# A change to a kernel

A Trainium2 kernel in raw Bass. Each change is traced through the code before it is run; then its result is given, and at the end why.

## The inputs

From the reference program:

~~~python
D_MODEL = 2048
BATCH = 1
SEQ = 1024
DEPTH = 1
CHUNK = 64
D_MIX = D_MODEL
EPS = 1e-6
A_WIDTH = D_MIX // 4
A_GROUPS = 4
A_GDIM = A_WIDTH // A_GROUPS
A_BLOCK = 128
B_HEAD_DIM = 64
B_HEADS = (D_MIX // 2) // B_HEAD_DIM
B_KV_HEADS = 4
B_GQA = B_HEADS // B_KV_HEADS
B_WIDTH = B_HEADS * B_HEAD_DIM
B_KV_WIDTH = B_KV_HEADS * B_HEAD_DIM
WINDOW = 128
WIN_CHUNKS = WINDOW // CHUNK
BAND = WIN_CHUNKS * CHUNK
C_WIDTH = D_MIX - A_WIDTH - B_WIDTH
POOL_SIZES = (2, 4, 8, 16)
C_GROUPS = 4
C_GDIM = C_WIDTH // C_GROUPS
REL_BUCKETS = 32
REL_MAX_DIST = 128
IN_SIZES = (A_WIDTH, A_WIDTH, A_WIDTH,
            B_WIDTH, B_KV_WIDTH, B_KV_WIDTH, B_WIDTH,
            C_WIDTH, C_WIDTH)
D_IN = A_WIDTH * 3 + B_WIDTH * 2 + B_KV_WIDTH * 2 + C_WIDTH * 2
kernel_name = "hybrid_gmlp_swa_pool_streaming_encoder"
_drawn_inputs = setup_inputs
def setup_inputs(seed: int = 0) -> dict:
    key = jax.random.key(seed)
    ks = jax.random.split(key, 13)
    f32 = jnp.float32
    n = lambda k, shape: jax.random.normal(k, shape, dtype=f32)
    return {
        "x": n(ks[0], (BATCH, SEQ, D_MODEL)),
        "norm_g": 1.0 + 0.1 * n(ks[1], (DEPTH, D_MODEL)),
        "w_in": n(ks[2], (DEPTH, D_MODEL, D_IN)) * D_MODEL ** -0.5,
        "a_ln_g": 1.0 + 0.1 * n(ks[3], (DEPTH, A_WIDTH)),
        "a_ln_b": 0.1 * n(ks[4], (DEPTH, A_WIDTH)),
        "a_w_s": n(ks[5], (DEPTH, A_GROUPS, A_BLOCK, A_BLOCK)) * A_BLOCK ** -0.5,
        "a_b_s": 1.0 + 0.1 * n(ks[6], (DEPTH, A_GROUPS, A_BLOCK)),
        "b_sinks": n(ks[7], (DEPTH, B_HEADS)),
        "rel_bias": 0.5 * n(ks[8], (REL_BUCKETS, B_HEADS)),
        "c_w_pool": n(ks[9], (DEPTH, C_GROUPS, C_GDIM, C_GDIM)) * C_GDIM ** -0.5,
        "c_scale": 1.0 + 0.1 * n(ks[10], (DEPTH, C_WIDTH)),
        "w_out": n(ks[11], (DEPTH, D_MIX, D_MODEL)) * D_MIX ** -0.5,
        "final_g": 1.0 + 0.1 * n(ks[12], (D_MODEL,)),
    }
def setup_inputs(seed=0):
    import zlib
    import numpy as np
    out = dict(_drawn_inputs(seed))
    spreads = {}
    factors = {'a_ln_g': 3.791,
     'a_ln_b': 3.707,
     'a_b_s': 2.991,
     'b_sinks': 33.159,
     'rel_bias': 3.246,
     'c_scale': 2.752}
    for name, (base, spread) in spreads.items():
        noise = np.random.default_rng([zlib.crc32(name.encode()), seed]).standard_normal(out[name].shape)
        drawn = base * np.exp(spread * noise) if base else spread * noise
        out[name] = __import__('jax').numpy.asarray(drawn.astype(out[name].dtype))
    for name, factor in factors.items():
        out[name] = (out[name] * factor).astype(out[name].dtype)
    return out
~~~

## The kernel

This version passes the check below. Parts that the changes do not touch are left out, as marked.

~~~python
import math
from contextlib import ExitStack
import numpy as np
import concourse.bass as bass
from concourse import mybir
ALU = mybir.AluOpType
ACT = mybir.ActivationFunctionType
AX = mybir.AxisListType
F32 = mybir.dt.float32
F32R = mybir.dt.float32r
P = 128
SEQ, D = 1024, 2048
HALVES = 2
HS = SEQ // HALVES
ST = HS // P
KT = D // P
CHUNK = 64
# ... lines 18 to 26 stand in the diff
TOTAL = 2 * GROUPS + 4
N_OUTPUTS = 6
G_LN = G_Q + 4
GW = 2048
# ... lines 31 to 33 left out
T_TILES = 34
M_A, M_C = 8, 12
# ... lines 36 to 41 left out
        return 8 + g - G_UA
    return 16 + (g - G_C) // 2
def is_t(g):
# ... lines 45 to 55 stand in the diff
    end = (G_VA, G_Q, G_OUT + 4, G_OUT + 8, G_OUT + 12, GROUPS)[u]
    if half == 1 and u == N_OUTPUTS - 1:
        last, end = (1, end) if st < 2 else (3, end + 4)
    else:
        last = ST - 1
    if st == last:
        eng.wait_ge(group_done, GROUPS * half + end)
    else:
        eng.wait_ge(bank_done[st], N_OUTPUTS * half + u + 1)
def tile_heads(i):
    return 8 * (i // 4) + i % 4, 8 * (i // 4) + 4 + i % 4
def build(nc, x, x_t, w, norm_g, ln_g, ln_b, w_s, b_s, sinks, rel_bias, one_hot, inv_count, w_pool,
          c_scale, final_g, out):
    table = nc.dram_tensor("rel_table", [CHUNK, HEADS, REL], F32).ap()
    with ExitStack() as ctx:
# ... lines 71 to 74 left out
        def sem(name):
            return ctx.enter_context(nc.semaphore(name))
        op_hi = sb("op_hi", [P, KT, HS], F32R)
        op_lo = sb("op_lo", [P, KT, HS], F32R)
        mix = sb("mix", [P, KT, HS])
        raw = sb("raw", [P, 2, GW])
        w_hi = sb("w_hi", [P, 2, GW], F32R)
        w_lo = sb("w_lo", [P, 2, GW], F32R)
        x_raw = sb("x_raw", [P, 2, HS])
        x_sq = sb("x_sq", [P, 2, HS])
        rstd_row = sb("rstd_row", [P, HS])
        k_hi = sb("k_hi", [P, KV_HEADS, CHUNK + HS], F32R)
        k_lo = sb("k_lo", [P, KV_HEADS, CHUNK + HS], F32R)
# ... lines 88 to 94 left out
        norm_g_sb = sb("norm_g_sb", [P, KT])
        ln_g_sb = sb("ln_g_sb", [P, 512])
        ln_b_sb = sb("ln_b_sb", [P, 512])
        w_s_sb = sb("w_s_sb", [P, 4, P])
        b_s_sb = sb("b_s_sb", [P, 4, P])
        sink_sb = sb("sink_sb", [P, HEADS])
        rel_sb = sb("rel_sb", [REL_BUCKETS, HEADS])
        one_hot_sb = sb("one_hot_sb", [REL_BUCKETS, REL])
        table_sb = sb("table_sb", [HEADS, REL])
        bias = sb("bias", [P, HEADS, P])
        inv_sb = sb("inv_sb", [P, 4, HIST])
        w_pool_sb = sb("w_pool_sb", [P, 4, P])
        c_scale_sb = sb("c_scale_sb", [P, 4])
        final_g_sb = sb("final_g_sb", [P, D])
        ones = sb("ones", [P, P])
# ... lines 110 to 112 left out
        eps_sb = sb("eps_sb", [P, 1])
        root_row = sb("root_row", [P, 4])
        rstd_col = sb("rstd_col", [P, 4])
        root_ln = sb("root_ln", [P, 4])
# ... lines 117 to 124 left out
        ssq = sb("ssq", [P, ST, 4])
        ssq_sum = sb("ssq_sum", [P, ST])
        root_y = sb("root_y", [P, ST])
        rstd_y = sb("rstd_y", [P, ST])
        pre, act = x_raw[:, 0, :], x_sq[:, 0, :]
        k_stage = (q_t, pre)
        residual = [probs, probs_t, q_t, aux]
        T = [psum(f"t_bank{i}") for i in range(2)]
# ... lines 133 to 143 stand in the diff
                                                       sem("x_acc_done"))
        x_read = sem("x_read")
        m_hi_done, m_lo_done = sem("m_hi_done"), sem("m_lo_done")
        consts_loaded, consts_set = sem("consts_loaded"), sem("consts_set")
        table_done, table_copied, table_stored, bias_loaded = (sem("table_done"), sem("table_copied"),
                                                               sem("table_stored"), sem("bias_loaded"))
        stats_done, root_done, rstd_done = sem("stats_done"), sem("root_done"), sem("rstd_done")
        t_evac, v_evac, v_saved, va_evac = sem("t_evac"), sem("v_evac"), sem("v_saved"), sem("va_evac")
        v_ready = sem("v_ready")
        ln_var, ln_root, ln_done = sem("ln_var"), sem("ln_root"), sem("ln_done")
        q_hi_done, q_lo_done, k_hi_done, k_lo_done = (sem("q_hi_done"), sem("q_lo_done"), sem("k_hi_done"),
                                                      sem("k_lo_done"))
        k_saved = sem("k_saved")
        s_ready, shifted, exp_done, p_ready = sem("s_ready"), sem("shifted"), sem("exp_done"), sem("p_ready")
        pt_ready, pt_evac, o_ready, o_evac = sem("pt_ready"), sem("pt_evac"), sem("o_ready"), sem("o_evac")
        gate_fn, gate_used = sem("gate_fn"), sem("gate_used")
        sgu_ready, pool_in, pool_ready = sem("sgu_ready"), sem("pool_in"), sem("pool_ready")
        res_loaded = [sem(f"res_loaded{i}") for i in range(ST)]
        y_evac, y_scaled, y_inverted, ssq_done, ssq_summed, y_root, y_normed, y_stored = (sem("y_evac"), sem("y_scaled"), sem("y_inverted"), sem("ssq_done"), sem("ssq_summed"), sem("y_root"),
                                                        sem("y_normed"), sem("y_stored"))
# ... lines 164 to 166 left out
        def _(sp):
            def store(sp, half, st):
                if half == 0:
                    sp.wait_ge(y_normed, st + 1)
                else:
                    sp.wait_ge(y_normed, ST + 2 * st + 2)
                    sp.wait_ge(y_scaled, st + 1)
                s0 = HS * half + P * st
# ... lines 175 to 214 stand in the diff
                        sp.wait_ge(table_stored, 16)
                        for q0 in (0, CHUNK):
                            sp.dma_start(bias[q0:q0 + CHUNK, :, :],
                                         bass.AP(table.tensor, 127 - CHUNK, [[HEADS * REL - 1, CHUNK], [REL, HEADS], [1, P]])
                                         ).then_inc(bias_loaded, 16)
                    if G_OUT <= g < GROUPS and g % 4 == 1:
                        c = (g - G_OUT) // 4
                        n = 4 * half + c
                        if c == 0:
                            sp.wait_ge(m_lo_done, KT * (half + 1))
# ... lines 225 to 246 left out
        def _(pool):
            settled = [0]
            def settle(ins):
                settled[0] += 1
                ins.then_inc(pool_settled, 1)
                pool.wait_ge(pool_settled, settled[0])
# ... lines 253 to 264 left out
        def _(sc):
            def square_y(half, c, sts=range(ST)):
                for st in sts:
                    n = ST * (4 * half + c) + st
                    sc.wait_ge(y_evac, n + 1)
                    if n >= 1:
                        sc.wait_ge(ssq_done, n)
                    sc.activation(E[1][:], mix[:, 4 * st + c, :], ACT.Square,
                                  accum_out=ssq[:, st, c:c + 1]).then_inc(ssq_done, 1)
            def root_of_y(half):
# ... lines 275 to 305 stand in the diff
                    sc.activation(rstd_row[:], src, ACT.Square).then_inc(x_sq_done, 1)
                else:
# ... lines 308 to 322 stand in the diff
                if n >= 1:
                    sc.wait_ge(s_ready, 2 * n)
                for a in range(2):
                    rows = slice(64 * a, 64 * a + 64)
                    sc.activation(q_stack[rows, a, :], q_t[rows, 0:HS], ACT.Copy).then_inc(q_hi_done, 1)
            def mix_hi(half, kt):
                if kt < 12:
                    sc.wait_ge(x_read, 3 * half + kt // 4 + 1)
                else:
# ... lines 332 to 342 stand in the diff
                    G = GROUPS * half + g
                    if g == G_VA:
                        sc.wait_ge(v_saved, half + 1)
                        for st in range(ST):
                            wait_output(sc, bank_done, group_done, half, 0, st)
                            sc.activation(v[:, st, :], N[st][:, 0:256], ACT.Copy, scale=rstd_col[:, st:st + 1]
                                          ).then_inc(v_evac, 1)
                    if g == G_Q:
                        if half == 1:
                            sc.wait_ge(y_stored, 16 * ST)
                        for st in range(ST):
                            wait_output(sc, bank_done, group_done, half, 1, st)
                            sc.activation(mix[:, M_A:M_A + 4, P * st:P * st + P],
                                          N[st][:].rearrange("p (j d) -> p j d", j=4), ACT.Gelu,
                                          scale=rstd_col[:, st:st + 1]).then_inc(va_evac, 1)
                    if 2 <= G + 1 < TOTAL:
                        split_hi(G + 1)
# ... lines 360 to 370 stand in the diff
                        sc.activation(root_ln[:], mean_var[:, :, 1], ACT.Sqrt, bias=eps_sb[:]
                                      ).then_inc(ln_root, 1)
                    if g >= 1 and is_gate(g - 1):
                        n = GATES * half + gate_index(g - 1)
                        sc.wait_ge(t_evac, T_TILES * half + t_index(g - 1) + 1)
                        if n >= 1:
                            sc.wait_ge(gate_used, n)
                        if g - 1 < G_UA:
                            sc.activation(act[:, 0:HS], pre[:, 0:HS], ACT.Tanh, scale=0.5).then_inc(gate_fn, 1)
# ... lines 380 to 387 stand in the diff
                    if 0 <= n < PIECES:
                        m = PIECES * half + n
                        sc.wait_ge(pt_ready, m + 1)
                        if m >= 1:
                            sc.wait_ge(o_ready, m)
                        sc.activation(probs_t[:, 0:512], PT_bank[:], ACT.Copy).then_inc(pt_evac, 1)
# ... lines 394 to 402 left out
                    if g == G_OUT:
                        mix_hi(half, KT - 1)
                    if G_OUT + 4 <= g < GROUPS and g % 4 == 0:
                        square_y(half, (g - G_OUT) // 4 - 1)
                    if half == 1 and g == 0:
                        square_y(0, 3)
# ... lines 409 to 420 stand in the diff
            def settle(ins):
# ... lines 422 to 431 stand in the diff
                src = mix[:, kt, :] if half == 0 else x_raw[:, kt % 2, :]
                ve.wait_ge(x_hi_done, KT * half + kt + 1)
                ve.scalar_tensor_tensor(out=op_lo[:, kt, :], in0=src, scalar=norm_g_sb[:, kt:kt + 1],
                                        in1=op_hi[:, kt, :].bitcast(F32), op0=ALU.mult, op1=ALU.subtract
                                        ).then_inc(x_lo_done, 1)
            def mix_lo(half, kt):
                ve.wait_ge(m_hi_done, KT * half + kt + 1)
                ve.tensor_tensor(op_lo[:, kt, :], mix[:, kt, :], op_hi[:, kt, :].bitcast(F32), ALU.subtract
                                 ).then_inc(m_lo_done, 1)
            def take(half, g, dst):
                ve.tensor_tensor(dst, T[t_index(g) % 2][:], rstd_row[:], ALU.mult).then_inc(t_evac, 1)
                ve.wait_ge(t_evac, T_TILES * half + t_index(g) + 1)
            def gate_ready(half, g):
                ve.wait_ge(gate_fn, GATES * half + gate_index(g) + 1)
            def softmax_scores(half, n):
# ... lines 447 to 450 left out
                for c in range(2):
                    rows = slice(64 * c, 64 * c + 64)
                    for a in range(2):
                        last = ve.scalar_tensor_tensor(
# ... lines 455 to 464 left out
                settle(ve.tensor_reduce(row_max[:], scores, AX.X, ALU.max))
                settle(ve.tensor_tensor(row_max[:].rearrange("p (h t) -> p h t", h=2),
                                        row_max[:].rearrange("p (h t) -> p h t", h=2), sink4, ALU.max))
                ve.tensor_tensor(sink_d[:].rearrange("p (h t) -> p h t", h=2), sink4,
                                 row_max[:].rearrange("p (h t) -> p h t", h=2), ALU.subtract
# ... lines 470 to 485 stand in the diff
                    own, other = slice(64 * a, 64 * a + 64), slice(64 - 64 * a, 128 - 64 * a)
                    ve.tensor_tensor(q_stack[other, a, :], q_t[own, 0:HS], q_stack[own, a, :].bitcast(F32),
                                     ALU.subtract).then_inc(q_lo_done, 1)
# ... lines 489 to 504 left out
            def pool_means(half, j):
                window = POOLS[j]
                bufs, src = (probs_t, q_t), probs
                for m in range(j + 1):
                    lo, by, dst = 2 ** (m + 1) - 1, 2 ** m, bufs[m % 2]
# ... lines 510 to 512 left out
                last = ve.scalar_tensor_tensor(out=aux[:, HIST:HIST + HS], in0=src[:, HIST:HIST + HS],
                                               scalar=1.0 / window, in1=probs[:, HIST:HIST + HS],
                                               op0=ALU.mult, op1=ALU.subtract)
                if half == 0:
                    settle(last)
                    settle(ve.tensor_tensor(head_sum[:], src[:, HIST:2 * HIST], inv_sb[:, j, :], ALU.mult))
                    last = ve.tensor_tensor(aux[:, HIST:2 * HIST], head_sum[:], probs[:, HIST:2 * HIST],
                                            ALU.subtract)
                last.then_inc(pool_in, 1)
            def take_y(half, c, sts=range(ST)):
                for st in sts:
                    wait_output(ve, bank_done, group_done, half, 2 + c, st)
                    ve.wait_ge(res_loaded[st], 16 * (4 * half + c + 1))
                    ve.tensor_tensor(mix[:, 4 * st + c, :], N[st][:], residual[st][:, 0:512], ALU.add
                                     ).then_inc(y_evac, 1)
# ... lines 528 to 530 left out
            def norm_y(st):
                if st == 0:
                    ve.wait_ge(y_root, 1)
                    ve.reciprocal(rstd_y[:], root_y[:]).then_inc(y_inverted, 1)
                    ve.wait_ge(y_inverted, 1)
                row = mix[:, 4 * st:4 * st + 4, :].rearrange("p c d -> p (c d)")
                ve.scalar_tensor_tensor(out=row, in0=row, scalar=rstd_y[:, st:st + 1], in1=final_g_sb[:],
                                        op0=ALU.mult, op1=ALU.mult).then_inc(y_normed, 1)
            def weigh_y(c):
                ve.wait_ge(ssq_done, 16 + 4 * c + 4)
# ... lines 541 to 572 stand in the diff
                    if G_OUT + 4 <= g < GROUPS and g % 4 == 0:
                        take_y(half, (g - G_OUT) // 4 - 1)
# ... lines 575 to 583 stand in the diff
                        sum_ssq()
                    if half == 1 and 1 <= g <= ST:
# ... lines 586 to 610 stand in the diff
                        ve.tensor_copy(v_prev[0:64, 1:ST, :], v[64:128, 0:ST - 1, :]).then_inc(v_ready, 1)
                    if g == G_Q:
                        for st in range(ST):
# ... lines 614 to 656 left out
                    if h >= 0 and is_gate(h):
# ... lines 658 to 679 left out
                        else:
                            j = (h - G_C) // 2
                            ve.wait_ge(pool_ready, 4 * half + j + 1)
                            ve.scalar_tensor_tensor(out=mix[:, M_C + j, :], in0=E[1][:],
                                                    scalar=c_scale_sb[:, j:j + 1], in1=act[:, 0:HS],
                                                    op0=ALU.mult, op1=ALU.mult).then_inc(gate_used, 1)
# ... lines 686 to 688 left out
                    if g == G_OUT - 1:
                        for kt in range(KT - 1):
                            mix_lo(half, kt)
                    if g == G_OUT:
                        mix_lo(half, KT - 1)
# ... lines 694 to 700 stand in the diff
                return part[:, slot, at:at + n]
            def three(psum_out, stat, mov, first, last):
# ... lines 703 to 715 stand in the diff
                    mm = three(bank[:], (w_tile(w_hi, G % 2, at, P), w_tile(w_lo, G % 2, at, P)),
# ... lines 717 to 723 stand in the diff
                if n >= 2:
                    pe.wait_ge(t_evac, n - 1)
# ... lines 726 to 738 stand in the diff
                    if k % (len(kts) // 2) == 0:
                        split_ready(G, k // (len(kts) // 2))
                    if g >= G_OUT and g < G_OUT + 4:
                        pe.wait_ge(m_lo_done, KT * half + kt + 1)
                    for st in sts:
                        pos = slice(P * st, P * st + P)
                        if kt == 0:
                            n_free(half, g, st)
                        mm = three(N[st][:, 0:width], (op_hi[:, kt, pos], op_lo[:, kt, pos]),
                                   (w_tile(w_hi, G % 2, width * k, width), w_tile(w_lo, G % 2, width * k, width)),
# ... lines 749 to 754 stand in the diff
                    pe.wait_ge(y_evac, ST * 3 + st + 1)
                if g == G_VA:
                    pe.wait_ge(v_evac, ST * half + st + 1)
# ... lines 758 to 762 left out
            def scores(half, n):
# ... lines 764 to 770 left out
                for a in range(2):
                    for tl in range(2):
                        q0 = P * (2 * tp + tl)
                        for part in (k_hi, k_lo):
                            mm = pe.matmul(S_bank[a][:, WINDOW * tl:WINDOW * tl + WINDOW], q_stack[:, a, q0:q0 + P],
# ... lines 776 to 778 left out
            def transpose(half, n):
# ... lines 780 to 783 left out
                for b in range(4):
                    mm = pe.transpose(PT_bank[:, P * b:P * b + P], probs[:, P * b:P * b + P], ident[:])
                mm.then_inc(pt_ready, 1)
            def values(half, n):
# ... lines 788 to 793 left out
                for tl in range(2):
                    st = 2 * tp + tl
                    for a in range(2):
                        kv = 2 * (i // 4) + a
                        d, at = slice(64 * kv, 64 * kv + 64), (2 * a + tl) * P
                        for c, vals in enumerate((v_prev, v)):
                            mm = pe.matmul(O_bank[64 * a:64 * a + 64, P * tl + 64 * c:P * tl + 64 * c + 64],
                                           vals[:, st, d], probs_t[:, at + 64 * c:at + 64 * c + 64],
                                           start=True, stop=True)
                mm.then_inc(o_ready, 1)
            for half in range(HALVES):
# ... lines 805 to 815 stand in the diff
                        t_tile(half, g)
                    elif g < G_VA:
                        n_group(half, g, 256, range(8 * (g - G_V), 8 * (g - G_V) + 8))
                    elif g < G_Q:
                        n_group(half, g, 512, range(4 * (g - G_VA), 4 * (g - G_VA) + 4))
                    else:
                        k0 = 4 * ((g - G_OUT) % 4)
# ... lines 823 to 836 stand in the diff
                        values(half, g - SLOT_PV)
                    if 0 <= g - SLOT_PT < PIECES:
# ... lines 839 to 841 left out
                    if G_UA <= g < G_GA:
# ... lines 843 to 846 left out
                        for st in range(ST):
                            mm = pe.matmul(E[0][:, P * st:P * st + P], mix[:, M_A + j, P * st:P * st + P],
# ... lines 849 to 867 left out
    def rows(m, at, width):
        part = m[:, at:at + width].reshape(KT, P, width).transpose(1, 0, 2)
        n = GW // width
        return part.reshape(P, KT // n, GW).transpose(1, 0, 2)
    span = lambda a, n: np.arange(a, a + n)
    pair = lambda base, i: np.concatenate([span(base + DH * h, DH) for h in tile_heads(i)])
    parts = [tile(span(2560 + P * p, P)) for p in range(2)]
# ... lines 875 to 885 left out
    return np.ascontiguousarray(np.concatenate(parts, axis=0))
# ... lines 887 to 889 left out
    (x, norm_g, w_in, a_ln_g, a_ln_b, a_w_s, a_b_s, b_sinks, rel_bias, c_w_pool, c_scale, w_out, final_g) = (
        np.asarray(a) for a in (x, norm_g, w_in, a_ln_g, a_ln_b, a_w_s, a_b_s, b_sinks, rel_bias, c_w_pool,
                                c_scale, w_out, final_g))
    heads = np.array([h for i in range(8) for h in tile_heads(i)])
    one_hot = (t5_bucket(np.arange(REL) - 127)[None, :] == np.arange(REL_BUCKETS)[:, None]).astype(np.float32)
# ... lines 895 to 919 left out
~~~

## The check

Each version is built for the chip and then run in the instruction-level simulator with its race detector on. The run must end, and the outputs must be finite and agree with the reference within bounds. A version can fail by a data race, a semaphore race, a deadlock, NaN or inf, wrong values, a read of memory that it has not written, or a refusal by the build. The simulator fills memory that was never written with NaN and refuses most reads of bytes that still belong to an earlier tile. The race detector takes semaphore waits and drains, with what follows from them, as order. Queue order serves between TensorE's matmuls and transposes, except in the row-tile case below; on another engine it does not order a compute instruction's write after an earlier compute instruction's read, whatever the distance. It also counts as data races, when nothing orders them, two engines on one PSUM bank and 32-partition quadrant, reads included; two matmuls from different row tiles of one tiling mode into one bank and quadrant; and two Pool instructions in which different Q7 cores both read or both write the same 16 partitions, the cores being counted from each operand's start partition. A wait on an engine's compute instruction covers its earlier compute instructions. Most reads of SBUF or PSUM bytes last written under another tensor's name are refused, padding included.

## Change 1, to the kernel above

~~~diff
--- before.py
+++ after.py
@@ -18,9 +18,11 @@
 HEADS, KV_HEADS, DH = 16, 4, 64
 EPS = 1e-6
 REL_BUCKETS, REL_MAX_DIST = 32, 128
+COLS = 256
 REL = 192
 WINDOW = 3 * CHUNK
 POOLS = (2, 4, 8, 16)
+SQUARES_LAG = 6
 HIST = 16
 G_K, G_V, G_VA, G_Q, G_UA, G_GA, G_C, G_OUT, GROUPS = 0, 2, 4, 8, 24, 28, 32, 40, 56
 G_LAST = GROUPS - 4
@@ -45,11 +47,15 @@
     return g < G_V or G_Q <= g < G_OUT
 def is_gate(g):
     return (G_Q <= g < G_UA and g % 2 == 1) or G_UA <= g < G_C or (G_C <= g < G_OUT and g % 2 == 1)
-def split_index(G, sub):
-    return 2 * sub + G if G < 2 else 2 * G + sub
-def wait_loaded(eng, raw_loaded, first_loaded, G, sub):
+def split_parts(G):
+    return 4 if G < 2 else 2
+def split_index(G, part):
+    return 2 * part + G if G < 2 else 2 * (G - 2) + 8 + part
+def x_load(kt):
+    return kt if kt < 4 else 4 + (kt - 4) // 2
+def wait_loaded(eng, raw_loaded, first_loaded, G, part):
     if G < 2:
-        eng.wait_ge(first_loaded[2 * G + sub], 16)
+        eng.wait_ge(first_loaded[4 * G + part], 16)
     else:
         eng.wait_ge(raw_loaded[G % 2], 16 * (G // 2))
 def wait_output(eng, bank_done, group_done, half, u, st):
@@ -133,11 +139,12 @@
         N = [psum(f"n_bank{i}") for i in range(4)]
         E = [psum(f"e_bank{i}") for i in range(2)]
         S_bank, PT_bank, O_bank = (N[0], N[3]), N[1], N[2]
+        act_warm = sem("act_warm")
         raw_loaded = [sem(f"raw_loaded{i}") for i in range(2)]
-        first_loaded = [sem(f"first_loaded{i}") for i in range(4)]
+        first_loaded = [sem(f"first_loaded{i}") for i in range(8)]
         hi_done, lo_done, group_done = sem("hi_done"), sem("lo_done"), sem("group_done")
         norm_g_loaded = sem("norm_g_loaded")
-        x_loaded = [sem(f"x_loaded{i}") for i in range(KT // 2)]
+        x_loaded = [sem(f"x_loaded{i}") for i in range(x_load(KT - 1) + 1)]
         x_raw_loaded = [sem(f"x_raw_loaded{i}") for i in range(2)]
         bank_done = [sem(f"bank_done{i}") for i in range(ST)]
         x_hi_done, x_lo_done, x_sq_done, x_acc_done = (sem("x_hi_done"), sem("x_lo_done"), sem("x_sq_done"),
@@ -175,40 +182,43 @@
                 sp.dma_start(out[s0:s0 + P, :], mix[:, 4 * st:4 * st + 4, :].rearrange("p c d -> p (c d)")
                              ).then_inc(y_stored, 16)
             def load_group(G):
-                sp.wait_ge(lo_done, max(2 * (G - 1), 4))
+                sp.wait_ge(lo_done, split_index(G - 2, split_parts(G - 2) - 1) + 1)
                 g = G % GROUPS if G < 2 * GROUPS else G % GROUPS + G_LAST
                 sp.dma_start(raw[:, G % 2, :], w[g]).then_inc(raw_loaded[G % 2], 16)
-            def load_first(G, sub):
-                sp.dma_start(raw[:, G, 1024 * sub:1024 * sub + 1024], w[G, :, 1024 * sub:1024 * sub + 1024]
-                             ).then_inc(first_loaded[2 * G + sub], 16)
-            def load_x(a):
-                sp.dma_start(mix[:, 2 * a:2 * a + 2, :].rearrange("p k s -> p (k s)"),
-                             x_t[0, a // 2, :, 1024 * (a % 2):1024 * (a % 2) + 1024]).then_inc(x_loaded[a], 16)
-            sp.dma_start(norm_g_sb[:], norm_g).then_inc(norm_g_loaded, 16)
-            load_first(0, 0)
-            for a in range(KT // 4):
-                load_x(a)
-            load_first(1, 0)
-            for a in range(KT // 4, KT // 2):
-                load_x(a)
-            load_first(0, 1)
-            load_first(1, 1)
+            def load_first(G, part):
+                sp.dma_start(raw[:, G, 512 * part:512 * part + 512], w[G, :, 512 * part:512 * part + 512]
+                             ).then_inc(first_loaded[4 * G + part], 16)
+            def load_x(kt, n):
+                sp.dma_start(mix[:, kt:kt + n, :].rearrange("p k s -> p (k s)"),
+                             x_t[0, kt // 4, :, HS * (kt % 4):HS * (kt % 4 + n)]).then_inc(x_loaded[x_load(kt)], 16)
             def rows(a, n):
                 return bass.AP(a.tensor, 0, [[0, P], [1, n]])
-            for dst, src in ((rel_sb[:], rel_bias), (one_hot_sb[:], one_hot), (sink_sb[:], rows(sinks, HEADS)),
-                             (ln_g_sb[:], rows(ln_g, 512)), (ln_b_sb[:], rows(ln_b, 512)),
-                             (w_s_sb[:].rearrange("p g i -> p (g i)"), w_s),
-                             (b_s_sb[:].rearrange("p g i -> p (g i)"), rows(b_s, 512)),
-                             (inv_sb[:].rearrange("p g i -> p (g i)"), rows(inv_count, 4 * HIST)),
-                             (w_pool_sb[:].rearrange("p g i -> p (g i)"), w_pool), (c_scale_sb[:], c_scale),
-                             (final_g_sb[:], rows(final_g, D))):
-                sp.dma_start(dst, src).then_inc(consts_loaded, 16)
+            def load_constants():
+                for dst, src in ((rel_sb[:], rel_bias), (one_hot_sb[:], one_hot), (sink_sb[:], rows(sinks, HEADS)),
+                                 (ln_g_sb[:], rows(ln_g, 512)), (ln_b_sb[:], rows(ln_b, 512)),
+                                 (w_s_sb[:].rearrange("p g i -> p (g i)"), w_s),
+                                 (b_s_sb[:].rearrange("p g i -> p (g i)"), rows(b_s, 512)),
+                                 (inv_sb[:].rearrange("p g i -> p (g i)"), rows(inv_count, 4 * HIST)),
+                                 (w_pool_sb[:].rearrange("p g i -> p (g i)"), w_pool), (c_scale_sb[:], c_scale),
+                                 (final_g_sb[:], rows(final_g, D))):
+                    sp.dma_start(dst, src).then_inc(consts_loaded, 16)
+            load_first(0, 0)
+            sp.dma_start(norm_g_sb[:], norm_g).then_inc(norm_g_loaded, 16)
+            for part in range(4):
+                if part > 0:
+                    load_first(0, part)
+                n = 1 if part == 0 else 2
+                for kt in range(4 * part, 4 * part + 4, n):
+                    load_x(kt, n)
+                load_first(1, part)
             for half in range(HALVES):
                 for g in range(GROUPS + 4 * half):
                     G = GROUPS * half + g
                     if G + 2 < TOTAL:
                         load_group(G + 2)
-                    if half == 0 and g == 2:
+                    if half == 0 and g == 1:
+                        load_constants()
+                    if half == 0 and g == G_VA:
                         sp.wait_ge(table_copied, 1)
                         sp.dma_start(table.rearrange("q h r -> h q r"),
                                      table_sb[:].unsqueeze(1).broadcast_to([HEADS, CHUNK, REL])).then_inc(table_stored, 16)
@@ -275,31 +285,34 @@
                 sc.wait_ge(ssq_summed, half + 1)
                 sc.activation(root_y[:], ssq_sum[:], ACT.Sqrt, bias=eps_sb[:], scale=1.0 / D
                               ).then_inc(y_root, 1)
-            def finish_pair(p):
-                two = slice(2 * p, 2 * p + 2)
-                sc.wait_ge(ssq_summed, 2 + p)
-                sc.activation(root_y[:, two], ssq_sum[:, two], ACT.Sqrt, bias=eps_sb[:], scale=1.0 / D
+            def finish(st):
+                col = slice(st, st + 1)
+                sc.wait_ge(ssq_summed, 2 + st)
+                sc.activation(root_y[:, col], ssq_sum[:, col], ACT.Sqrt, bias=eps_sb[:], scale=1.0 / D
                               ).then_inc(y_root, 1)
-                sc.wait_ge(y_inverted, 2 + p)
-                for st in range(2 * p, 2 * p + 2):
-                    row = mix[:, 4 * st:4 * st + 2, :].rearrange("p c d -> p (c d)")
-                    sc.activation(row, row, ACT.Copy, scale=rstd_y[:, st:st + 1]).then_inc(y_scaled, 1)
-            def split_hi(G, subs=(0, 1)):
-                for sub in subs:
-                    wait_loaded(sc, raw_loaded, first_loaded, G, sub)
+                sc.wait_ge(y_inverted, 2 + st)
+                row = mix[:, 4 * st:4 * st + 2, :].rearrange("p c d -> p (c d)")
+                sc.activation(row, row, ACT.Copy, scale=rstd_y[:, col]).then_inc(y_scaled, 1)
+            def split_hi(G, parts=(0, 1)):
+                for part in parts:
+                    wait_loaded(sc, raw_loaded, first_loaded, G, part)
                     if G >= 2:
                         sc.wait_ge(group_done, G - 1)
-                    part = slice(1024 * sub, 1024 * sub + 1024)
+                    width = GW // split_parts(G)
+                    part = slice(width * part, width * part + width)
                     sc.activation(w_hi[:, G % 2, part], raw[:, G % 2, part], ACT.Copy).then_inc(hi_done, 1)
+            def x_tile(half, kt):
+                return mix[:, kt, :] if half == 0 else x_raw[:, kt % 2, :]
             def x_hi(half, kt):
-                src = mix[:, kt, :] if half == 0 else x_raw[:, kt % 2, :]
                 if half == 0:
-                    sc.wait_ge(x_loaded[kt // 2], 16)
+                    sc.wait_ge(x_loaded[x_load(kt)], 16)
                 else:
                     sc.wait_ge(x_raw_loaded[kt % 2], 16 * (kt // 2 + 1))
                     sc.wait_ge(group_done, G_LAST + kt // 4 + 1)
-                sc.activation(op_hi[:, kt, :], src, ACT.Copy, scale=norm_g_sb[:, kt:kt + 1]
+                sc.activation(op_hi[:, kt, :], x_tile(half, kt), ACT.Copy, scale=norm_g_sb[:, kt:kt + 1]
                               ).then_inc(x_hi_done, 1)
+            def x_square(half, kt):
+                src = x_tile(half, kt)
                 if kt == 0:
                     if half == 1:
                         sc.wait_ge(t_evac, T_TILES)
@@ -308,15 +321,14 @@
                     if kt >= 3:
                         sc.wait_ge(x_acc_done, (KT - 1) * half + kt - 2)
                     sc.activation(x_sq[:, kt % 2, :], src, ACT.Square).then_inc(x_sq_done, 1)
-            def k_tile_hi(half):
+            def k_tile_hi(half, pair):
                 if half == 1:
                     sc.wait_ge(k_saved, 2)
-                for pair in range(2):
-                    sc.wait_ge(t_evac, T_TILES * half + pair + 1)
-                    for a in range(2):
-                        for to in (a, 1 - a):
-                            sc.activation(k_hi[64 * to:64 * to + 64, 2 * pair + a, CHUNK:CHUNK + HS],
-                                          k_stage[pair][64 * a:64 * a + 64, 0:HS], ACT.Copy).then_inc(k_hi_done, 1)
+                sc.wait_ge(t_evac, T_TILES * half + pair + 1)
+                for a in range(2):
+                    for to in (a, 1 - a):
+                        sc.activation(k_hi[64 * to:64 * to + 64, 2 * pair + a, CHUNK:CHUNK + HS],
+                                      k_stage[pair][64 * a:64 * a + 64, 0:HS], ACT.Copy).then_inc(k_hi_done, 1)
             def q_tile_hi(half, i):
                 n = 8 * half + i
                 sc.wait_ge(t_evac, T_TILES * half + t_index(G_Q + 2 * i) + 1)
@@ -332,11 +344,17 @@
                     sc.wait_ge(group_done, GROUPS * half + G_OUT)
                 sc.wait_ge(gate_used, GATES * (half + 1) - (1 if kt < KT - 1 else 0))
                 sc.activation(op_hi[:, kt, :], mix[:, kt, :], ACT.Copy).then_inc(m_hi_done, 1)
-            sc.wait_ge(norm_g_loaded, 16)
-            for G, sub, kts in ((0, 0, range(8)), (1, 0, range(8, KT)), (0, 1, ()), (1, 1, ())):
-                split_hi(G, (sub,))
-                for kt in kts:
+            sc.wait_ge(consts_set, 1)
+            sc.activation(root_ln[:], ones[:, 0:4], ACT.Copy).then_inc(act_warm, 1)
+            for part in range(4):
+                split_hi(0, (part,))
+                if part == 0:
+                    sc.wait_ge(norm_g_loaded, 16)
+                for kt in range(4 * part, 4 * part + 4):
                     x_hi(0, kt)
+                    if kt >= SQUARES_LAG:
+                        x_square(0, kt - SQUARES_LAG)
+                split_hi(1, (part,))
             sc.wait_ge(consts_set, 3)
             for half in range(HALVES):
                 for g in range(GROUPS + 4 * half):
@@ -360,11 +378,15 @@
                     if half == 1 and g == 0:
                         for kt in range(12, KT):
                             x_hi(1, kt)
+                            x_square(1, kt)
+                    if half == 0 and g == 1:
+                        for kt in range(KT - SQUARES_LAG, KT):
+                            x_square(0, kt)
                     if g == G_V + 1:
                         sc.wait_ge(stats_done, half + 1)
-                        sc.activation(rstd_row[:], E[0][:], ACT.Sqrt, bias=eps_sb[:], scale=1.0 / D
+                        sc.activation(root_row[:], E[0][:, COLS:COLS + ST], ACT.Sqrt, bias=eps_sb[:], scale=1.0 / D
                                       ).then_inc(root_done, 1)
-                        sc.activation(root_row[:], E[1][:, 0:4], ACT.Sqrt, bias=eps_sb[:], scale=1.0 / D
+                        sc.activation(rstd_row[:], E[1][:], ACT.Sqrt, bias=eps_sb[:], scale=1.0 / D
                                       ).then_inc(root_done, 1)
                     if g == G_LN - 1:
                         sc.wait_ge(ln_var, half + 1)
@@ -380,8 +402,8 @@
                         else:
                             sc.activation(act[:, 0:HS], pre[:, 0:HS], ACT.Gelu if g - 1 < G_GA else ACT.Silu
                                           ).then_inc(gate_fn, 1)
-                    if g == G_V + 1:
-                        k_tile_hi(half)
+                    if g in (G_VA, G_VA + 1):
+                        k_tile_hi(half, g - G_VA)
                     if G_Q <= g - 1 < G_UA and (g - 1 - G_Q) % 2 == 0:
                         q_tile_hi(half, (g - 1 - G_Q) // 2)
                     n = g - 1 - SLOT_PT
@@ -409,12 +431,16 @@
                         root_of_y(0)
                     if half == 1 and g == GROUPS:
                         square_y(1, 3, range(2))
-                        finish_pair(0)
+                    if half == 1 and g == GROUPS + 1:
+                        for st in range(2):
+                            finish(st)
                     if half == 0 and g > G_LAST:
                         for kt in range(4 * (g - G_LAST - 1), 4 * (g - G_LAST)):
                             x_hi(1, kt)
-            square_y(1, 3, range(2, ST))
-            finish_pair(1)
+                            x_square(1, kt)
+            for st in range(2, ST):
+                square_y(1, 3, (st,))
+                finish(st)
         @block.vector
         def _(ve):
             settled = [0]
@@ -422,10 +448,11 @@
                 settled[0] += 1
                 ins.then_inc(dve_settled, 1)
                 ve.wait_ge(dve_settled, settled[0])
-            def split_lo(G, subs=(0, 1)):
-                for sub in subs:
-                    ve.wait_ge(hi_done, split_index(G, sub) + 1)
-                    part = slice(1024 * sub, 1024 * sub + 1024)
+            def split_lo(G, parts=(0, 1)):
+                for part in parts:
+                    ve.wait_ge(hi_done, split_index(G, part) + 1)
+                    width = GW // split_parts(G)
+                    part = slice(width * part, width * part + width)
                     ve.tensor_tensor(w_lo[:, G % 2, part], raw[:, G % 2, part], w_hi[:, G % 2, part].bitcast(F32),
                                      ALU.subtract).then_inc(lo_done, 1)
             def x_lo(half, kt):
@@ -470,16 +497,15 @@
                                  ).then_inc(shifted, 1)
                 ve.tensor_tensor(scores, scores, row_max[:].unsqueeze(2).broadcast_to([P, 4, P]),
                                  ALU.subtract).then_inc(shifted, 1)
-            def k_tile_lo(half):
-                for pair in range(2):
-                    for a in range(2):
-                        own = slice(64 * a, 64 * a + 64)
-                        ve.wait_ge(k_hi_done, 8 * half + 4 * pair + 2 * a + 1)
-                        for to in (a, 1 - a):
-                            ve.tensor_tensor(k_lo[64 * to:64 * to + 64, 2 * pair + a, CHUNK:CHUNK + HS],
-                                             k_stage[pair][own, 0:HS],
-                                             k_hi[own, 2 * pair + a, CHUNK:CHUNK + HS].bitcast(F32),
-                                             ALU.subtract).then_inc(k_lo_done, 1)
+            def k_tile_lo(half, pair):
+                for a in range(2):
+                    own = slice(64 * a, 64 * a + 64)
+                    ve.wait_ge(k_hi_done, 8 * half + 4 * pair + 2 * a + 1)
+                    for to in (a, 1 - a):
+                        ve.tensor_tensor(k_lo[64 * to:64 * to + 64, 2 * pair + a, CHUNK:CHUNK + HS],
+                                         k_stage[pair][own, 0:HS],
+                                         k_hi[own, 2 * pair + a, CHUNK:CHUNK + HS].bitcast(F32),
+                                         ALU.subtract).then_inc(k_lo_done, 1)
             def q_tile_lo(half, i):
                 for a in range(2):
                     ve.wait_ge(q_hi_done, 16 * half + 2 * i + a + 1)
@@ -541,32 +567,30 @@
                 for st in range(ST):
                     tile = mix[:, 4 * st + c, :]
                     settle(ve.tensor_tensor(tile, tile, final_g_sb[:, 512 * c:512 * c + 512], ALU.mult))
-            def finish_pair(p):
-                two = slice(2 * p, 2 * p + 2)
-                take_y(1, 3, range(2 * p, 2 * p + 2))
-                ve.wait_ge(ssq_done, 30 + 2 * p)
-                ve.tensor_reduce(ssq_sum[:, two], ssq[:, two, :], AX.X, ALU.add).then_inc(ssq_summed, 1)
-                ve.wait_ge(y_root, 2 + p)
-                ve.reciprocal(rstd_y[:, two], root_y[:, two]).then_inc(y_inverted, 1)
-                ve.wait_ge(y_inverted, 2 + p)
-                for st in range(2 * p, 2 * p + 2):
-                    tile = mix[:, 4 * st + 2, :]
-                    ve.tensor_scalar(tile, tile, rstd_y[:, st:st + 1], None, ALU.mult).then_inc(y_normed, 1)
-                    tile = mix[:, 4 * st + 3, :]
-                    ve.scalar_tensor_tensor(out=tile, in0=tile, scalar=rstd_y[:, st:st + 1],
-                                            in1=final_g_sb[:, 1536:2048], op0=ALU.mult, op1=ALU.mult
-                                            ).then_inc(y_normed, 1)
-            ve.wait_ge(norm_g_loaded, 16)
-            for G, sub, kts in ((0, 0, range(8)), (1, 0, range(8, KT)), (0, 1, ()), (1, 1, ())):
-                split_lo(G, (sub,))
-                for kt in kts:
-                    x_lo(0, kt)
+            def finish_sum(st):
+                ve.wait_ge(ssq_done, 29 + st)
+                ve.tensor_reduce(ssq_sum[:, st:st + 1], ssq[:, st, :], AX.X, ALU.add).then_inc(ssq_summed, 1)
+            def finish(st):
+                ve.wait_ge(y_root, 2 + st)
+                ve.reciprocal(rstd_y[:, st:st + 1], root_y[:, st:st + 1]).then_inc(y_inverted, 1)
+                ve.wait_ge(y_inverted, 2 + st)
+                tile = mix[:, 4 * st + 2, :]
+                ve.tensor_scalar(tile, tile, rstd_y[:, st:st + 1], None, ALU.mult).then_inc(y_normed, 1)
+                tile = mix[:, 4 * st + 3, :]
+                ve.scalar_tensor_tensor(out=tile, in0=tile, scalar=rstd_y[:, st:st + 1],
+                                        in1=final_g_sb[:, 1536:2048], op0=ALU.mult, op1=ALU.mult
+                                        ).then_inc(y_normed, 1)
             ve.memset(k_hi[:, :, 0:CHUNK].bitcast(F32), 0.0)
             ve.memset(k_lo[:, :, 0:CHUNK].bitcast(F32), 0.0)
             ve.memset(v_prev[:], 0.0)
             settle(ve.memset(hist[:], 0.0))
-            ve.wait_ge(consts_loaded, 16 * 11)
-            settle(ve.memset(w_s_sb[64:128, :, 0:64], 0.0))
+            for part in range(4):
+                split_lo(0, (part,))
+                if part == 0:
+                    ve.wait_ge(norm_g_loaded, 16)
+                for kt in range(4 * part, 4 * part + 4):
+                    x_lo(0, kt)
+                split_lo(1, (part,))
             for half in range(HALVES):
                 for g in range(GROUPS + 4 * half):
                     G = GROUPS * half + g
@@ -575,9 +599,15 @@
                     if half == 1 and g == 0:
                         take_y(0, 3)
                     if half == 1 and g == GROUPS:
-                        finish_pair(0)
+                        take_y(1, 3, range(2))
                     if 2 <= G + 1 < TOTAL:
                         split_lo(G + 1)
+                    if half == 1 and g == GROUPS:
+                        for st in range(2):
+                            finish_sum(st)
+                    if half == 1 and g == GROUPS + 1:
+                        for st in range(2):
+                            finish(st)
                     if half == 1 and g == 0:
                         for kt in range(12, KT):
                             x_lo(1, kt)
@@ -586,25 +616,28 @@
                         norm_y(g - 1)
                     if half == 1 and g in (G_OUT + 6, G_OUT + 10, G_OUT + 14):
                         weigh_y((g - G_OUT - 6) // 4)
-                    if g == 1 and half == 0:
+                    if g == G_V + 1 and half == 0:
                         ve.wait_ge(table_done, 1)
                         ve.tensor_copy(table_sb[:], E[0][0:HEADS, 0:REL]).then_inc(table_copied, 1)
+                        ve.wait_ge(consts_loaded, 16 * 11)
+                        settle(ve.memset(w_s_sb[64:128, :, 0:64], 0.0))
                     if g == 1 and half == 1:
                         for part in (k_hi, k_lo):
                             ve.tensor_copy(part[:, :, 0:CHUNK], part[:, :, HS:HS + CHUNK].bitcast(F32)
                                            ).then_inc(k_saved, 1)
                     if g == G_V + 1:
+                        ve.wait_ge(root_done, 2 * half + 1)
+                        ve.reciprocal(rstd_col[:], root_row[:]).then_inc(rstd_done, 1)
                         ve.wait_ge(root_done, 2 * half + 2)
                         ve.reciprocal(rstd_row[:], rstd_row[:]).then_inc(rstd_done, 1)
-                        ve.reciprocal(rstd_col[:], root_row[:]).then_inc(rstd_done, 1)
                         ve.wait_ge(rstd_done, 2 * half + 2)
-                        for pair in range(2):
-                            take(half, pair, k_stage[pair][:, 0:HS])
                         if half == 1:
                             ve.tensor_copy(v_prev[0:64, 0, :], v[64:128, ST - 1, :]).then_inc(v_saved, 1)
                         else:
                             ve.memset(v_prev[0:64, 0, :], 0.0).then_inc(v_saved, 1)
-                        k_tile_lo(half)
+                    if g in (G_VA, G_VA + 1):
+                        take(half, g - G_VA, k_stage[g - G_VA][:, 0:HS])
+                        k_tile_lo(half, g - G_VA)
                     if g == G_VA:
                         ve.wait_ge(v_evac, ST * (half + 1))
                         ve.tensor_copy(v_prev[64:128, :, :], v[0:64, :, :]).then_inc(v_ready, 1)
@@ -694,7 +727,10 @@
                     if half == 0 and g > G_LAST:
                         for kt in range(4 * (g - G_LAST - 1), 4 * (g - G_LAST)):
                             x_lo(1, kt)
-            finish_pair(1)
+            for st in range(2, ST):
+                take_y(1, 3, (st,))
+                finish_sum(st)
+                finish(st)
         @block.tensor
         def _(pe):
             def w_tile(part, slot, at, n):
@@ -703,13 +739,14 @@
                 pe.matmul(psum_out, stat[0], mov[0], start=first, stop=False)
                 pe.matmul(psum_out, stat[0], mov[1], start=False, stop=False)
                 return pe.matmul(psum_out, stat[1], mov[0], start=False, stop=last)
-            def split_ready(G, s):
-                pe.wait_ge(lo_done, split_index(G, s) + 1)
-            def t_products(half, g, sub):
+            def split_ready(G, part):
+                pe.wait_ge(lo_done, split_index(G, part) + 1)
+            def t_products(half, g, part):
                 G = GROUPS * half + g
                 bank = T[t_index(g) % 2]
-                split_ready(G, sub)
-                for kt in range(8 * sub, 8 * sub + 8):
+                split_ready(G, part)
+                n = KT // split_parts(G)
+                for kt in range(n * part, n * part + n):
                     if g == 0:
                         pe.wait_ge(x_lo_done, KT * half + kt + 1)
                     at = P * kt
@@ -717,7 +754,7 @@
                                (op_hi[:, kt, :], op_lo[:, kt, :]), kt == 0, kt == KT - 1)
                     if g == G_OUT - 1 and kt % 4 == 3 and kt < KT - 1:
                         mm.then_inc(x_read, 1)
-                if sub == 1:
+                if part == split_parts(G) - 1:
                     mm.then_inc(group_done, 1)
             def t_free(half, g):
                 n = T_TILES * half + t_index(g)
@@ -726,13 +763,13 @@
             def k_tiles(half):
                 t_free(half, 0)
                 t_free(half, 1)
-                for sub in range(2):
+                for part in range(split_parts(GROUPS * half)):
                     for g in range(2):
-                        t_products(half, g, sub)
+                        t_products(half, g, part)
             def t_tile(half, g):
                 t_free(half, g)
-                for sub in range(2):
-                    t_products(half, g, sub)
+                for part in range(2):
+                    t_products(half, g, part)
             def n_group(half, g, width, kts, sts=range(ST)):
                 G = GROUPS * half + g
                 for k, kt in enumerate(kts):
@@ -749,6 +786,21 @@
                                    kt == 0, kt == KT - 1)
                         if kt == KT - 1 and st != sts[-1]:
                             mm.then_inc(bank_done[st], 1)
+                mm.then_inc(group_done, 1)
+            def last_groups():
+                g = GROUPS + 2
+                for st in (2, 3):
+                    for k in range(8):
+                        G, kt, at = GROUPS + g + k // 4, 8 + k, 512 * (k % 4)
+                        if k % 2 == 0:
+                            split_ready(G, k % 4 // 2)
+                        pos = slice(P * st, P * st + P)
+                        mm = three(N[st][:], (op_hi[:, kt, pos], op_lo[:, kt, pos]),
+                                   (w_tile(w_hi, G % 2, at, 512), w_tile(w_lo, G % 2, at, 512)), False, kt == KT - 1)
+                        if st == 3 and k == 3:
+                            mm.then_inc(group_done, 1)
+                    if st == 2:
+                        mm.then_inc(bank_done[st], 1)
                 mm.then_inc(group_done, 1)
             def n_free(half, g, st):
                 if g == G_V and half == 1:
@@ -805,11 +857,6 @@
                 for g in range(GROUPS + 4 * half):
                     if g == 0:
                         k_tiles(half)
-                        if half == 0:
-                            pe.wait_ge(consts_set, 3)
-                            pe.wait_ge(consts_loaded, 16 * 11)
-                            pe.matmul(E[0][0:HEADS, 0:REL], rel_sb[:], one_hot_sb[:], start=True, stop=True
-                                      ).then_inc(table_done, 1)
                     elif g == 1:
                         pass
                     elif is_t(g):
@@ -823,14 +870,20 @@
                         sts = range(ST)
                         if half == 1 and g >= G_LAST:
                             sts = range(2) if g < GROUPS else range(2, ST)
-                        n_group(half, g, 512, range(k0, k0 + 4), sts)
+                        if g < GROUPS + 2:
+                            n_group(half, g, 512, range(k0, k0 + 4), sts)
+                        elif g == GROUPS + 2:
+                            last_groups()
                     if g == 2:
                         pe.wait_ge(x_acc_done, (KT - 1) * (half + 1))
                         if half == 0:
-                            pe.wait_ge(table_copied, 1)
-                        pe.matmul(E[0][:], ones[:], rstd_row[:], start=True, stop=True)
+                            pe.wait_ge(consts_set, 3)
+                            pe.wait_ge(consts_loaded, 16 * 11)
+                            pe.matmul(E[0][0:HEADS, 0:REL], rel_sb[:], one_hot_sb[:], start=True, stop=True
+                                      ).then_inc(table_done, 1)
+                        pe.matmul(E[1][:], ones[:], rstd_row[:], start=True, stop=True)
                         for st in range(ST):
-                            mm = pe.matmul(E[1][:, st:st + 1], rstd_row[:, P * st:P * st + P], ones[:, 0:1],
+                            mm = pe.matmul(E[0][:, COLS + st:COLS + st + 1], rstd_row[:, P * st:P * st + P], ones[:, 0:1],
                                            start=True, stop=True)
                         mm.then_inc(stats_done, 1)
                     if 0 <= g - SLOT_PV < PIECES:
~~~

### Trace

1. Hunks in order.
- Constants `COLS = 256`, `SQUARES_LAG = 6`.
- `split_parts`, `split_index`, `x_load`: groups 0 and 1 split into four 512-column parts.
- Semaphores: `act_warm`, 8 `first_loaded`, 10 `x_loaded`.
- SP: new `lo_done` target, load order, constants at g=1, table store at `G_VA`.
- ACT: `finish(st)`, `split_hi` widths, `x_square` split off, `k_tile_hi` per pair.
- ACT prologue: warm copy `ones` to `root_ln`, lagged squares.
- ACT loop: roots read `E[0][:, 256:260]` and `E[1]`; `k_tile_hi` at g=4,5; tail.
- DVE: `split_lo`, `k_tile_lo`, `finish_sum`, `finish`, prologue, table copy at g=3, reciprocals swapped, `take` at g=4,5.
- PE: `t_products` parts, `last_groups` (N[2], N[3]), table matmul moved to g=2, stats banks swapped.

2. Split counts. ACT increments `hi_done` in the order (0,0),(1,0),(0,1),(1,1),...,(1,3): `2*part+G` gives 0..7. G=2 gives 8,9; G=115 gives 234,235. DVE's order is the same. `load_group(2)` waits for `split_index(0,3)+1 = 7`, `load_group(3)` for 8, `load_group(4)` for 10; each is the last `w_lo` part that reads that `raw` slot. In `t_products`, `group_done` rises once per group, at `part == split_parts(G) - 1`. For half 1, `split_parts(56)` = 2, n = 8. The counts agree.

3. x loads. kt 0..3 go to semaphores 0..3 singly; pairs (4,5)..(14,15) go to 4..9, and `x_load(15)` = 9. Columns `HS*(kt%4)` to `HS*(kt%4+n)` stay within 2048. Every semaphore has one DMA. Each `x_square` follows its own `x_hi` on ACT, whose wait covers the load. `x_sq_done` order stays 0..15. The accumulation lines are left out.

4. Progress in the opening. SP g=0 needs `lo_done` 7, g=1 needs 8, then constants are issued. PE g=2 finishes its `n_group` (needs `split_lo(2)` at DVE g=1, `split_hi(2)` at ACT g=1), then waits `x_acc_done` 15. Squares 10..15 sit at ACT g=1 after `split_hi(2)`, which needs load 2, issued at SP g=0, and `group_done` 1. `consts_loaded` 176 comes from SP without a further wait. No cycle here.

5. Progress at g=3..5. ACT g=3: `split_hi(4)` needs `group_done` 3, given in PE g=2; SP issued load 4 at g=2 on `lo_done` 10. The roots follow. DVE g=3 sets `v_saved`. ACT g=4 waits it, evacuates `v`, does `split_hi(5)`, then `k_tile_hi(0)` waits `t_evac` 1. DVE g=4 does `split_lo(5)` and then `take`. SP g=4 issues load 6 on `lo_done` 14 (DVE g=3), then waits `table_copied` (DVE g=3). All targets are reachable.

6. Bank E[0] in half 0. The Trainium skill, "PSUM — Partial Sum Buffer", states that two engines on one bank and quadrant collide even at disjoint columns and even when both read. The accesses at g=2 and g=3:
- PE g=2: `pe.matmul(E[0][0:HEADS, 0:REL], ...).then_inc(table_done, 1)`, partitions 0..15, quadrant 0.
- PE g=2, later: four `pe.matmul(E[0][:, COLS + st:COLS + st + 1], ...)`, all 128 partitions, then `stats_done`.
- ACT g=3: `sc.activation(root_row[:], E[0][:, COLS:COLS + ST], ...)` after `stats_done`.
- DVE g=3: `ve.tensor_copy(table_sb[:], E[0][0:HEADS, 0:REL])` after `ve.wait_ge(table_done, 1)`.

7. Is the DVE copy ordered after PE's column matmuls? `table_done` fires before them, and PE's `pe.wait_ge(table_copied, 1)` is removed. DVE's earlier work at g=3 matters: `if 2 <= G + 1 < TOTAL: split_lo(G + 1)` comes first. `split_lo(4)` waits `hi_done` 13 and 14, from ACT's `split_hi(4)`, which waits `group_done` 3. That increment is on the last matmul of `n_group` at g=2, issued before the table and stats matmuls. So that chain covers nothing in the `if g == 2` block. The printed lines give DVE no path to `stats_done` before the copy.

8. Is the copy ordered against ACT's root read? ACT g=3 runs `split_hi(4)` before the `if g == G_V + 1` block, so `hi_done` 14 precedes the read of E[0]. DVE's `ve.wait_ge(root_done, 2 * half + 1)` stands after the copy, the `consts_loaded` wait and the memset. ACT waits only on `stats_done`; PE does not wait `table_copied`, so no order exists the other way. Only SP waits on `table_copied`. The lines between `x_lo(1, kt)` and the copy are the half-1 blocks `sum_ssq`, `norm_y`, `weigh_y`; one context line there is not printed and belongs to the `sum_ssq()` condition. In the old code the stats matmul into E[0] waited for `table_copied`. Now DVE's read of E[0] quadrant 0 is unordered against both the PE writes at columns 256..259 and ACT's read of them: a bank conflict.

9. Values in E[0]. Each `start=True` clears written-bits and leaves data; nothing accumulates there, so table columns 0..191 survive. E[1] is read by ACT only after `stats_done`, and `rstd_row` is overwritten after the matmuls that read it.

10. Warm copy. `ones[:, 0:4]` is read after `consts_set` 1; which Pool write gives that first increment is left out. The later write of `root_ln` at `G_LN - 1` is on the same engine behind `ln_var`; `act_warm` is never waited on in the printed lines, but DVE's waits on later ACT increments cover it.

11. Squares against the overwrite of `mix`. Squares 10..15 read `mix` at ACT g=1; the Gelu write to `mix[:, 8:12]` at g=8 follows waits on PE, which waited `x_acc_done` 15. In half 1 `x_square(1, kt)` directly follows `x_hi`, as before.

12. T banks. `take` for pairs 0,1 now at g=4,5; PE reuses T at g=8 through `t_free` with `t_evac` n-1, so order holds. DVE's own `rstd_done` wait at g=3 covers `rstd_row`.

13. Tail. `last_groups`: G=114 for k 0..3, 115 for k 4..7, kt 8..15, slots 0 and 1. `bank_done[2]` rises once, `group_done` twice, reaching 116 = 56+60, which `wait_output` asks for st=3. `finish_sum(st)` waits `ssq_done` 29+st: n = 4*7+st, and n+1 gives 29..32. `ssq_summed`, `y_root`, `y_inverted` reach 2+st; stores wait `y_normed` 6,8,10,12. ACT `finish(0)` at g=57 follows `split_hi(114)`; DVE's `finish_sum` came at g=56. `split_hi(115)` at g=58 needs `group_done` 114 from PE g=57. The tail runs through.

14. Weighing. Counts and progress hold in steps 2 to 5 and 13. New operands are legal, and space is unchanged apart from seven more semaphores. The conflict of steps 7 and 8 arises at g=2..3 of half 0 and has no ordering wait on any schedule. The forecast is a data race on PSUM bank E[0], quadrant 0, between DVE's table copy and the PE writes or the ACT read at columns 256..259.

Verdict before the run: it fails with a data race (chance of passing: 4 in 100).

### Result

The version failed with a data race.

~~~text
PsumBankConflict: PSUM bank conflict (core 0): DVE READ(e_bank0) and the earlier PE WRITE(e_bank0) both use PSUM bank 6, partitions 0-31, and nothing orders them: the earlier instruction is PE instruction #198 and engine DVE is only synchronized with PE instructions through #193.
Prior Instruction I-4368 :  PE Matmult out=[dt.float32@e_bank0_set+259:[[512, 128], [1, 1]]] in=[dt.float32@ones_set:[[128, 128], [1, 1]], dt.float32@rstd_row_set+384:[[512, 128], [1, 128]]] start_tensor_calc=True stop_tensor_calc=True tile_size=(128, 128) tile_position=(0, 0)  update:S[stats_done]++1
Current Instruction I-2082 : DVE TensorCopy wait:S[table_done]>=1 out=[dt.float32@table_sb_set:[[192, 16], [1, 192]]] in=[dt.float32@e_bank0_set:[[512, 16], [1, 192]]]  update:S[table_copied]++1
~~~

## Trying a fix

Steps 7 and 8 found this fault. The DVE `TensorCopy`, I-2082, waits only `table_done`; PE's column-259 `Matmult`, I-4368 and instruction #198, lies beyond #193. Waiting `root_done` 1 before the copy orders both PE's column writes and ACT's `root_row` read ahead of it.

~~~diff
--- before.py
+++ after.py
@@ -619,4 +619,5 @@
                     if g == G_V + 1 and half == 0:
                         ve.wait_ge(table_done, 1)
+                        ve.wait_ge(root_done, 1)
                         ve.tensor_copy(table_sb[:], E[0][0:HEADS, 0:REL]).then_inc(table_copied, 1)
                         ve.wait_ge(consts_loaded, 16 * 11)
~~~

ACT's first root reads E[0] after `stats_done`, so `root_done` 1 puts the copy behind every E[0] access at g=2 and g=3. ACT reaches that root through `split_hi(4)`, which needs nothing from the copy, and SP waits `table_copied` only at `G_VA`, so no cycle shows in printed lines. PE's next use of E[0] follows later `lo_done` waits. Table columns 0..191 survive. A fault hidden in the left-out Pool or constant lines is the main risk. Chance of passing: 84 in 100.

The patched version passed the check.

The run confirms that `root_done` 1 orders DVE's table copy after both PE's column writes and ACT's root read, without deadlock; the patched version was not run on a chip. The patch cures the fault and keeps the shared bank. It gives up overlap of the copy with the stats matmuls and the first root. Another place is PE: a `table_copied` wait before the column matmuls.

## Why change 1 failed

The Trainium skill, "PSUM — Partial Sum Buffer", gives the rule: two engines may not use one bank and 32-partition quadrant unordered, even at disjoint columns. Before the change, `pe.wait_ge(table_copied, 1)` held back PE's later write into `E[0]`.

On a chip an overlap raises `PSUM_COLLISION` and corrupts reads per that page; whether the timing overlaps is not run.

The trace in hindsight. Step 7 decided it: the wait on the table matmul covers nothing issued after it. Step 8's second pair, DVE's copy against ACT's root read, is not reported; the patched version orders that pair too. One statement of step 8 is false, without effect on the verdict: no context line there is unprinted, since `sum_ssq()` belongs to the printed `if half == 1 and g == 0:` that also holds `x_lo(1, kt)`. Steps 3 and 4 rested on left-out accumulation lines, step 10 on left-out Pool lines; the patched version's pass settles those in the simulator.

To carry over. When a change packs a second matmul result into unused columns of a PSUM bank, check that every other engine's access to that bank and quadrant is ordered against every matmul into it, not only against the one that wrote the columns it reads, and against the accesses of the remaining engines too. Look also at what a removed wait between that read and later PE writes used to protect.
